# Rework of the norm statistics: squares folded on the Vector engine before a one-column matmul, LN sums started per conv block, norm steps rescheduled, Pool constants moved earlier

A Trainium2 kernel in raw Bass, reviewed for correctness before it was run.

## The reference

~~~python
import jax, jax.numpy as jnp
from jax import lax
import numpy as np
D_MODEL = 1024
BATCH = 1
SEQ = 1024
DEPTH = 2
DEC_BATCH = 8
DEC_SEQ = 16
PAST_LEN = 512
CHUNK = 64
N_LEFT_CHUNKS = 8
BAND_PAST = N_LEFT_CHUNKS * CHUNK
A_HEADS = 8
A_HEAD_DIM = 64
A_WIDTH = A_HEADS * A_HEAD_DIM
MAX_REL = 128
B_WIDTH = D_MODEL - A_WIDTH
CONV_WIDTH = 31
C_HEADS = 8
C_KEY_DIM = 128
C_VAL_DIM = D_MODEL // C_HEADS
C_WIDTH = C_HEADS * C_VAL_DIM
D_FF = ((8 * D_MODEL // 3 + 255) // 256) * 256
N_EVEN = (DEPTH + 1) // 2
N_ODD = DEPTH // 2
EPS = 1e-6
NEG = -1e30
kernel_name = "hybrid_chunk_stream_encoder_step"
def rmsnorm(x, g):
    xf = x.astype(jnp.float32)
    y = xf * lax.rsqrt(jnp.mean(xf * xf, axis=-1, keepdims=True) + EPS)
    return (y * g.astype(jnp.float32)).astype(x.dtype)
def layernorm(x, g, b):
    xf = x.astype(jnp.float32)
    mu = jnp.mean(xf, axis=-1, keepdims=True)
    var = jnp.mean(jnp.square(xf - mu), axis=-1, keepdims=True)
    y = (xf - mu) * lax.rsqrt(var + EPS)
    return (y * g.astype(jnp.float32) + b.astype(jnp.float32)).astype(x.dtype)
def rel_bias_lookup(rel_bias, rel):
    return rel_bias[:, jnp.clip(rel, -MAX_REL, MAX_REL) + MAX_REL].astype(jnp.float32)
def band_attention_prompt(q, k, v, rel_bias):
    Bsz, T, H, Dh = q.shape
    nc = T // CHUNK
    band = BAND_PAST + CHUNK
    kp = jnp.pad(k, ((0, 0), (BAND_PAST, 0), (0, 0), (0, 0)))
    vp = jnp.pad(v, ((0, 0), (BAND_PAST, 0), (0, 0), (0, 0)))
    qc = q.reshape(Bsz, nc, CHUNK, H, Dh).swapaxes(0, 1)
    offs_q = jnp.arange(CHUNK)
    offs_k = jnp.arange(band)
    bias = rel_bias_lookup(rel_bias, offs_q[:, None] + BAND_PAST - offs_k[None, :])
    scale = A_HEAD_DIM ** -0.5
    def one_chunk(args):
        c, qb = args
        start = c * CHUNK
        kb = lax.dynamic_slice_in_dim(kp, start, band, axis=1)
        vb = lax.dynamic_slice_in_dim(vp, start, band, axis=1)
        valid = (start - BAND_PAST + offs_k) >= 0
        s = jnp.einsum('bqhd,bkhd->bhqk', qb, kb).astype(jnp.float32) * scale + bias[None]
        s = jnp.where(valid[None, None, None, :], s, NEG)
        p = jax.nn.softmax(s, axis=-1).astype(vb.dtype)
        return jnp.einsum('bhqk,bkhd->bqhd', p, vb)
    out = lax.map(one_chunk, (jnp.arange(nc), qc))
    return out.swapaxes(0, 1).reshape(Bsz, T, H, Dh)
def band_attention_sample(q, k_new, v_new, k_cache, v_cache, rel_bias):
    W = k_cache.shape[1]
    L = q.shape[1]
    k = jnp.concatenate([k_cache.astype(k_new.dtype), k_new], axis=1)
    v = jnp.concatenate([v_cache.astype(v_new.dtype), v_new], axis=1)
    rel = (W + jnp.arange(L))[:, None] - jnp.arange(W + L)[None, :]
    bias = rel_bias_lookup(rel_bias, rel)
    s = jnp.einsum('bqhd,bkhd->bhqk', q, k).astype(jnp.float32) * (A_HEAD_DIM ** -0.5) + bias[None]
    p = jax.nn.softmax(s, axis=-1).astype(v.dtype)
    return jnp.einsum('bhqk,bkhd->bqhd', p, v)
def conv_module(pre_glu, conv_hist, conv_w, conv_b, ln_g, ln_b):
    a, g = jnp.split(pre_glu, 2, axis=-1)
    u = a * jax.nn.sigmoid(g)
    u_ext = jnp.concatenate([conv_hist.astype(u.dtype), u], axis=1)
    y = lax.conv_general_dilated(u_ext, conv_w[:, None, :].astype(u.dtype), window_strides=(1,),
                                 padding='VALID', dimension_numbers=('NWC', 'WIO', 'NWC'),
                                 feature_group_count=B_WIDTH) + conv_b
    y = jax.nn.silu(layernorm(y, ln_g, ln_b))
    return y, u_ext[:, -(CONV_WIDTH - 1):]
def mixer_ab(h, k_cache, v_cache, conv_hist, w_in, rel_bias, conv_w, conv_b, ln_g, ln_b, w_out):
    Bsz, T, _ = h.shape
    z = h @ w_in
    q = z[..., :A_WIDTH].reshape(Bsz, T, A_HEADS, A_HEAD_DIM)
    k = z[..., A_WIDTH:2 * A_WIDTH].reshape(Bsz, T, A_HEADS, A_HEAD_DIM)
    v = z[..., 2 * A_WIDTH:3 * A_WIDTH].reshape(Bsz, T, A_HEADS, A_HEAD_DIM)
    pre_glu = z[..., 3 * A_WIDTH:]
    if k_cache is None:
        att = band_attention_prompt(q, k, v, rel_bias)
        keep = min(BAND_PAST, T)
        new_k, new_v = k[:, T - keep:], v[:, T - keep:]
        conv_hist = jnp.zeros((Bsz, CONV_WIDTH - 1, B_WIDTH), h.dtype)
    else:
        att = band_attention_sample(q, k, v, k_cache, v_cache, rel_bias)
        new_k, new_v = k, v
    conv_out, new_hist = conv_module(pre_glu, conv_hist, conv_w, conv_b, ln_g, ln_b)
    out = jnp.concatenate([att.reshape(Bsz, T, A_WIDTH), conv_out], axis=-1) @ w_out
    return out, new_k, new_v, new_hist
def hgrn2_chunk(S, q, k, v, logf):
    L = q.shape[1]
    G = jnp.cumsum(logf, axis=1)
    causal = jnp.tril(jnp.ones((L, L), dtype=bool))
    diff = G[:, :, None] - G[:, None, :]
    decay = jnp.exp(jnp.where(causal[None, :, :, None, None], diff, -jnp.inf))
    A = jnp.einsum('bthk,bshk,btshk->bhts', q, k, decay)
    o = jnp.einsum('bhts,bshv->bthv', A, v) + jnp.einsum('bthk,bhkv->bthv', q * jnp.exp(G), S)
    GL = G[:, -1]
    kd = k * jnp.exp(GL[:, None] - G)
    S_new = jnp.exp(GL)[..., None] * S + jnp.einsum('bshk,bshv->bhkv', kd, v)
    return S_new, o
def mixer_c(h, S0, w_in, lb, gn_g, w_out):
    Bsz, T, _ = h.shape
    z = h @ w_in
    qx, fx, ix, gx = jnp.split(z, 4, axis=-1)
    hk = (Bsz, T, C_HEADS, C_KEY_DIM)
    q = qx.reshape(hk).astype(jnp.float32)
    f = lb + (1.0 - lb) * jax.nn.sigmoid(fx.reshape(hk).astype(jnp.float32))
    logf = jnp.log(f)
    k = 1.0 - f
    v = ix.reshape(Bsz, T, C_HEADS, C_VAL_DIM).astype(jnp.float32)
    if S0 is None:
        nc = T // CHUNK
        def to_chunks(a):
            return a.reshape(Bsz, nc, CHUNK, *a.shape[2:]).swapaxes(0, 1)
        def step(S, xs):
            qc, kc, vc, lc = xs
            return hgrn2_chunk(S, qc, kc, vc, lc)
        S_init = jnp.zeros((Bsz, C_HEADS, C_KEY_DIM, C_VAL_DIM), jnp.float32)
        S, o = lax.scan(step, S_init, (to_chunks(q), to_chunks(k), to_chunks(v), to_chunks(logf)))
        o = o.swapaxes(0, 1).reshape(Bsz, T, C_HEADS, C_VAL_DIM)
    else:
        S, o = hgrn2_chunk(S0.astype(jnp.float32), q, k, v, logf)
    o = rmsnorm(o, gn_g).reshape(Bsz, T, C_WIDTH).astype(h.dtype) * jax.nn.silu(gx)
    return o @ w_out, S.astype(h.dtype)
def swiglu(h, w_in, w_out):
    a, b = jnp.split(h @ w_in, 2, axis=-1)
    return (jax.nn.silu(a) * b) @ w_out
def setup_inputs(seed: int = 0) -> dict:
    key = jax.random.key(seed)
    ks = jax.random.split(key, 24)
    f32 = jnp.float32
    nrm = lambda k, shp, s: jax.random.normal(k, shp, f32) * s
    wa = min(BAND_PAST, PAST_LEN)
    return {
        "x_prompt": nrm(ks[0], (BATCH, SEQ, D_MODEL), 1.0),
        "x_sample": nrm(ks[1], (DEC_BATCH, DEC_SEQ, D_MODEL), 1.0),
        "cache_a_k": nrm(ks[2], (N_EVEN, DEC_BATCH, wa, A_HEADS, A_HEAD_DIM), 1.0),
        "cache_a_v": nrm(ks[3], (N_EVEN, DEC_BATCH, wa, A_HEADS, A_HEAD_DIM), 1.0),
        "state_conv": nrm(ks[4], (N_EVEN, DEC_BATCH, CONV_WIDTH - 1, B_WIDTH), 0.5),
        "state_hgrn": nrm(ks[5], (N_ODD, DEC_BATCH, C_HEADS, C_KEY_DIM, C_VAL_DIM), 0.5),
        "attn_norm": 1.0 + nrm(ks[6], (DEPTH, D_MODEL), 0.02),
        "ffn_norm": 1.0 + nrm(ks[7], (DEPTH, D_MODEL), 0.02),
        "final_norm": 1.0 + nrm(ks[8], (D_MODEL,), 0.02),
        "w_in_ab": nrm(ks[9], (N_EVEN, D_MODEL, 3 * A_WIDTH + 2 * B_WIDTH), D_MODEL ** -0.5),
        "rel_bias": nrm(ks[10], (N_EVEN, A_HEADS, 2 * MAX_REL + 1), 0.1),
        "conv_w": nrm(ks[11], (N_EVEN, CONV_WIDTH, B_WIDTH), CONV_WIDTH ** -0.5),
        "conv_b": nrm(ks[12], (N_EVEN, B_WIDTH), 0.02),
        "conv_ln_g": 1.0 + nrm(ks[13], (N_EVEN, B_WIDTH), 0.02),
        "conv_ln_b": nrm(ks[14], (N_EVEN, B_WIDTH), 0.02),
        "w_out_ab": nrm(ks[15], (N_EVEN, D_MODEL, D_MODEL), D_MODEL ** -0.5),
        "w_in_c": nrm(ks[16], (N_ODD, D_MODEL, 4 * C_WIDTH), D_MODEL ** -0.5),
        "lower_bounds": nrm(ks[17], (DEPTH, C_HEADS * C_KEY_DIM), 1.0),
        "c_norm_g": 1.0 + nrm(ks[18], (N_ODD, C_VAL_DIM), 0.02),
        "w_out_c": nrm(ks[19], (N_ODD, C_WIDTH, D_MODEL), C_WIDTH ** -0.5),
        "ffn_w_in": nrm(ks[20], (DEPTH, D_MODEL, 2 * D_FF), D_MODEL ** -0.5),
        "ffn_w_out": nrm(ks[21], (DEPTH, D_FF, D_MODEL), D_FF ** -0.5),
    }
def reference(x_prompt, x_sample, cache_a_k, cache_a_v, state_conv, state_hgrn,
              attn_norm, ffn_norm, final_norm, w_in_ab, rel_bias, conv_w, conv_b,
              conv_ln_g, conv_ln_b, w_out_ab, w_in_c, lower_bounds, c_norm_g, w_out_c,
              ffn_w_in, ffn_w_out):
    lb_all = jnp.cumsum(jax.nn.softmax(lower_bounds.astype(jnp.float32), axis=0), axis=0)
    lb_all = lb_all - lb_all[0]
    yp, ys = x_prompt, x_sample
    akp, avp, cvp, hgp = [], [], [], []
    aks, avs, cvs, hgs = [], [], [], []
    for li in range(DEPTH):
        hp = rmsnorm(yp, attn_norm[li])
        hs = rmsnorm(ys, attn_norm[li])
        if li % 2 == 0:
            e = li // 2
            wts = (w_in_ab[e], rel_bias[e], conv_w[e], conv_b[e], conv_ln_g[e], conv_ln_b[e], w_out_ab[e])
            mp, kp_, vp_, cp_ = mixer_ab(hp, None, None, None, *wts)
            ms, ks_, vs_, cs_ = mixer_ab(hs, cache_a_k[e], cache_a_v[e], state_conv[e], *wts)
            akp.append(kp_); avp.append(vp_); cvp.append(cp_)
            aks.append(ks_); avs.append(vs_); cvs.append(cs_)
        else:
            o = li // 2
            lb = lb_all[li].reshape(C_HEADS, C_KEY_DIM)
            mp, sp_ = mixer_c(hp, None, w_in_c[o], lb, c_norm_g[o], w_out_c[o])
            ms, ss_ = mixer_c(hs, state_hgrn[o], w_in_c[o], lb, c_norm_g[o], w_out_c[o])
            hgp.append(sp_); hgs.append(ss_)
        yp = yp + mp
        ys = ys + ms
        yp = yp + swiglu(rmsnorm(yp, ffn_norm[li]), ffn_w_in[li], ffn_w_out[li])
        ys = ys + swiglu(rmsnorm(ys, ffn_norm[li]), ffn_w_in[li], ffn_w_out[li])
    y_prompt = rmsnorm(yp, final_norm)
    y_sample = rmsnorm(ys, final_norm)
    return (y_prompt, y_sample,
            jnp.stack(akp), jnp.stack(avp), jnp.stack(cvp), jnp.stack(hgp),
            jnp.stack(aks), jnp.stack(avs), jnp.stack(cvs), jnp.stack(hgs))
_drawn_inputs = setup_inputs
def setup_inputs(seed=0):
    import zlib
    import numpy as np
    out = dict(_drawn_inputs(seed))
    spreads = {}
    factors = {'final_norm': 8.944,
     'rel_bias': 6.801,
     'conv_ln_g': 3.891,
     'conv_ln_b': 3.675,
     'c_norm_g': 21.923,
     'ffn_norm': 3.581}
    for name, (base, spread) in spreads.items():
        noise = np.random.default_rng([zlib.crc32(name.encode()), seed]).standard_normal(out[name].shape)
        drawn = base * np.exp(spread * noise) if base else spread * noise
        out[name] = __import__('jax').numpy.asarray(drawn.astype(out[name].dtype))
    for name, factor in factors.items():
        out[name] = (out[name] * factor).astype(out[name].dtype)
    return out
~~~

## The kernel before

This version passed the check below.

Parts that the change does not touch are left out, as marked.

~~~python
import numpy as np
from contextlib import ExitStack
import concourse.bass as bass
from concourse import mybir
F32 = mybir.dt.float32
F32R = mybir.dt.float32r
I32 = mybir.dt.int32
U8 = mybir.dt.uint8
ALU = mybir.AluOpType
ACT = mybir.ActivationFunctionType
AX = mybir.AxisListType
P = 128
D = 1024
KT = D // P
SEQ = 1024
NB = 8
NS = 16
TOK = SEQ + NB * NS
NT = TOK // P
PT_TILES = SEQ // P
TH = 384
N3 = TOK // TH
TPT = TH // P
AH, AD = 8, 64
AW = AH * AD
AB = AW // P
CACHE = 512
CW = 31
HIST = CW - 1
CH = 8
FF = 2816
FJ = FF // P
NCH = FJ // 2
EPS = 1e-6
NEG = -1e30
LEVELS = 7
SLEVELS = 4
SMALL = dict(cw=(0, AB * CW), cb=(124, AB), lg=(128, AB), lb=(132, AB), gain=(136, 5 * KT),
             low=(176, 2 * CH), gn=(192, 1))
NSMALL = 193
class Tally:
    def __init__(self):
        self.base, self.now, self.step, self.i = {}, {}, {}, None
    def __call__(self, name):
        n = self.base.get(name, 0) + self.now.get(name, 0)
        if self.i is not None and self.step.get(name, 0):
            return self.i * self.step[name] + n
# ... lines 48 to 50 left out
    def enter(self, i, **step):
        for k, v in self.now.items():
            self.base[k] = self.base.get(k, 0) + v
        self.now, self.step, self.i = {}, step, i
    def leave(self, times):
        assert {k: v for k, v in self.now.items() if v} == {k: v for k, v in self.step.items() if v}, (self.now, self.step)
        for k, v in self.step.items():
            self.base[k] = self.base.get(k, 0) + v * times
        self.now, self.step, self.i = {}, {}, None
def need(eng, sem, value):
# ... lines 61 to 63 left out
def encoder(nc, x_t, w_ab, w_oab, w_c, w_oc, w_fi, w_fo, small_d, rel_d, kc_d, vc_d, hist_d, state_d,
            y_o, k_o, v_o, cvp_o, cvs_o, hgp_o, hgs_o):
    with ExitStack() as ctx:
        sb = lambda name, shape, dt=F32: ctx.enter_context(nc.sbuf_tensor(name, shape, dt))
        sem = lambda name: ctx.enter_context(nc.semaphore(name))
        X = sb("X", [P, KT, TOK])
        HAH = sb("HAH", [P, AB, TOK], F32R)
        HAL = sb("HAL", [P, AB, TOK], F32R)
        with nc.sbuf_tensor("CACHES", [P, KT * TOK], F32) as CACHES:
            pass
        HBH = sb("HBH", [P, AB, TOK], F32R)
        HBL = sb("HBL", [P, AB, TOK], F32R)
        WR = sb("WR", [P, 3, D])
        WH = sb("WH", [P, 3, D], F32R)
        WL = sb("WL", [P, 3, D], F32R)
        small = sb("small", [P, NSMALL])
        ident = sb("ident", [P, P])
        ones = sb("ones", [P, P])
        lvl_mask = sb("lvl_mask", [P, LEVELS, P], U8)
        low = sb("low", [P, 6, CH])
        parity_i = sb("parity_i", [P, 3], I32)
        parity = sb("parity", [P, 2])
        rt = sb("rt", [P, 16])
        ri = sb("ri", [P, 16])
        nmax = sb("nmax", [P, 2])
        rmax = sb("rmax", [P, 2])
        psum_ = sb("psum_", [P, 4])
        rsum = sb("rsum", [P, 2])
        late = sb("late", [1, P])
        minus = sb("minus", [1, 64])
        eps = sb("eps", [P, 1])
        rq = sb("rq", [P, N3 * TPT])
        with ExitStack() as c2:
            s2 = lambda name, shape, dt=F32: c2.enter_context(nc.sbuf_tensor(name, shape, dt))
            HF1 = s2("HF1", [P, KT, TH])
            s2("norm_gap", [P, 6 * TOK - KT * TH])
            HF0 = s2("HF0", [P, KT, TH])
            SQ = s2("SQ", [P, KT, TH])
            DG = s2("DG", [P, TPT, P])
            DP = s2("DP", [P, TPT, P])
        with ExitStack() as c2:
            s2 = lambda name, shape, dt=F32: c2.enter_context(nc.sbuf_tensor(name, shape, dt))
            VTOK = s2("VTOK", [P, NT, AW])
            Y = s2("Y", [P, AB, TOK])
            with ExitStack() as c3:
                s3 = lambda name, shape, dt=F32: c3.enter_context(nc.sbuf_tensor(name, shape, dt))
                EV = s3("EV", [P, N3, TH])
                UP = s3("UP", [P, HIST + SEQ])
                US = s3("US", [P, AB, NB, HIST + NS])
                CO = s3("CO", [P, AB, HIST])
            BT = s2("BT", [P, AH, 2 * P])
            with ExitStack() as c3:
                s3 = lambda name, shape, dt=F32: c3.enter_context(nc.sbuf_tensor(name, shape, dt))
                LSQ = s3("LSQ", [P, AB, TH])
                LDG = s3("LDG", [P, TPT, P])
            PR = s2("PR", [P, 2, 5 * P])
            PRT = s2("PRT", [P, 2, 5 * P])
            BS = s2("BS", [P, P + NS])
        with ExitStack() as c2:
            s2 = lambda name, shape, dt=F32: c2.enter_context(nc.sbuf_tensor(name, shape, dt))
            UH = s2("UH", [P, 2, 2, TOK], F32R)
            UL = s2("UL", [P, 2, 2, TOK], F32R)
            SG = s2("SG", [P, N3, TH])
            UF = s2("UF", [P, N3, TH])
        with ExitStack() as c2:
            s2 = lambda name, shape, dt=F32: c2.enter_context(nc.sbuf_tensor(name, shape, dt))
            FG = s2("FG", [P, 2, TOK])
            QC = s2("QC", [P, 2, TOK])
            VC = s2("VC", [P, 2, NT, P])
            KC = s2("KC", [P, TOK])
            AM = s2("AM", [P, NT, P])
            TA = s2("TA", [P, TOK // 2])
            TB = s2("TB", [P, TOK // 4])
            TS = s2("TS", [P, 2 * NB])
            KD = s2("KD", [P, NT, P])
            VT = s2("VT", [P, N3, TH])
            S0 = s2("S0", [P, NB, P])
            SS = s2("SS", [P, PT_TILES, P])
            VM = s2("VM", [P, 2, P])
        PS = ctx.enter_context(nc.psum_tensor("PS", [P, 8, 512], F32))
        PSF = PS[:, :, :].rearrange("p b n -> p (b n)")
        xd = nc.dram_tensor("x_spill", [P, KT * TOK], F32).ap()
        padded = nc.dram_tensor("rel_padded", [AH, 512], F32)
        skewed = nc.dram_tensor("rel_skewed", [P, AH, 512], F32)
        KCA = CACHES[:, 0:4096].rearrange("p (s f n) -> p s f n", s=2, f=AB)
        VCA = CACHES[:, 4096:8192].rearrange("p (s f n) -> p s f n", s=2, f=AB)
        QB = CACHES[:, 8192:9216].rearrange("p (s f n) -> p s f n", s=2, f=AB)
        QT = lambda b: X[:, b, :]
        KTT = lambda b: X[:, AB + b, :]
# ... lines 153 to 159 left out
        third = lambda n: slice(n * TH, (n + 1) * TH)
        tile = lambda t: slice(t * P, (t + 1) * P)
        s_in = [sem(f"s_in{n}") for n in range(N3)]
        s_small = sem("s_small")
# ... lines 164 to 166 left out
        s_bt = sem("s_bt")
        s_bias = sem("s_bias")
        s_const = sem("s_const")
        s_dc = sem("s_dc")
        s_raw = [sem(f"s_raw{i}") for i in range(3)]
        s_hi = sem("s_hi")
        s_lo = [sem(f"s_lo{i}") for i in range(3)]
        s_sq = sem("s_sq")
        s_ms = sem("s_ms")
        s_pk = sem("s_pk")
        s_rt = sem("s_rt")
        s_dg = sem("s_dg")
        s_rb = sem("s_rb")
        s_hf = sem("s_hf")
        s_hhi = sem("s_hhi")
        s_hlo = sem("s_hlo")
        s_full = {k: sem(f"s_full_{k}") for k in ("g", "a", "q", "k", "v", "vt")}
        s_got = {k: sem(f"s_got_{k}") for k in ("g", "a", "q", "k", "v", "vt")}
        s_cv = sem("s_cv")
        s_co = sem("s_co")
        s_kc = [sem(f"s_kc{i}") for i in range(2)]
# ... lines 188 to 268 left out
        def sync_program(sp):
            T = Tally()
# ... lines 271 to 273 left out
            def ab(j, first=False):
                for slot, m in ((0, 16), (1, 12), (2, 0), (0, 4), (1, 8)):
                    if first and m == 12:
                        sp.wait_ge(s_rel, 32)
                    if first and m == 0:
                        sp.wait_ge(s_const, N_CONST)
                    if first and m == 4:
                        sp.wait_ge(s_hlo, 2 * N3)
# ... lines 282 to 338 left out
        N_CONST = 4 + 5 * LEVELS
        X_AB = N3 * KT
        XC_START = X_AB + NCH * KT * N3
        X_C = XC_START + N3 * KT
        X_END = X_C + NCH * KT * N3
        H_AB = 2 * N3
        H_ABO = H_AB + N3
        H_F0 = H_ABO + 2 * N3
        H_C = H_F0 + 2 * N3
        H_CO = H_C + 2 * N3
        H_F1 = H_CO + 2 * N3
        HF_END = 11 * N3
        def pool_program(pool):
            rel = WR[0:AH, 1, 0:P + 257]
            pool.dma_start(rel[:, P:], rel_d).then_inc(s_rel, 16)
            pool.wait_ge(s_rel, 16)
            pool.tensor_copy(rel[:, 0:P], rel[:, P:P + 1].to_broadcast([AH, P])).then_inc(s_pad, 1)
            pool.wait_ge(s_pad, 1)
            pool.dma_start(padded.ap()[:, 0:P + 257], rel).then_inc(s_rel, 16)
            pool.wait_ge(s_rel, 32)
            pool.dma_start(skewed.ap()[:, :, 0:P + 257],
                           bass.AP(tensor=padded, offset=0, ap=[[0, P], [512, AH], [1, P + 257]])).then_inc(s_rel, 16)
            pool.memset(ident[:, :], 0.0).then_inc(s_const, 1)
            pool.memset(ones[:, :], 1.0).then_inc(s_const, 1)
            pool.wait_ge(s_const, 2)
            pool.affine_select(out=ident[:, :], in_=ident[:, :], compare_op=ALU.not_equal, fill=1.0,
                               base=0, pattern=[[-1, P]], channel_multiplier=1).then_inc(s_const, 1)
            pool.iota(parity_i[:, 0:1], pattern=[[0, 1]], base=0, channel_multiplier=1).then_inc(s_const, 1)
            mf = WR[:, 2, 0:P]
            n = 4
            for lv in range(LEVELS):
                w = 1 << lv
                nb = P // (2 * w)
                pool.memset(mf, 0.0).then_inc(s_const, 1)
                n += 1
                pool.wait_ge(s_const, n)
                right = mf.rearrange("p (b two w) -> p b two w", two=2, w=w)[:, :, 1, :]
                pool.memset(right, 1.0).then_inc(s_const, 1)
                n += 1
                pool.wait_ge(s_const, n)
                for base, st, cm in ((0, -2 * w, 1), (w - 1, 2 * w, -1)):
                    pool.affine_select(out=right, in_=right, compare_op=ALU.is_ge, fill=0.0, base=base,
                                       pattern=[[st, nb], [0, w]], channel_multiplier=cm).then_inc(s_const, 1)
                    n += 1
                    pool.wait_ge(s_const, n)
                pool.tensor_copy(lvl_mask[:, lv, :], mf).then_inc(s_const, 1)
                n += 1
                pool.wait_ge(s_const, n)
            pool.wait_ge(s_rel, 48)
            pool.wait_ge(s_cv, 2 * CW * AB)
            pool.wait_ge(s_co, AB)
            pool.dma_start(cvp_o, CO[:, :, :]).then_inc(s_outc, 16)
# ... lines 391 to 412 left out
        def product(out, slot, n):
            mm = None
            for k in range(KT):
                wh, wl = WH[:, slot, tile(k)], WL[:, slot, tile(k)]
                nc.tensor.matmul(out, wh, hh(k, third(n)), start=(k == 0), stop=False)
                nc.tensor.matmul(out, wh, hl(k, third(n)), start=False, stop=False)
                mm = nc.tensor.matmul(out, wl, hh(k, third(n)), start=False, stop=(k == KT - 1))
            return mm
        def norm_act(act, T, x_done, cut=None, final=False):
            def squares(n):
                if x_done is None:
                    act.wait_ge(s_in[n], 16)
                else:
                    act.wait_ge(s_x, x_done(n))
                need(act, s_ms, T("ms"))
                for half in range(2):
                    ks = slice(half * AB, (half + 1) * AB)
                    act.activation(SQ[:, ks, :], X[:, ks, third(n)], ACT.Square).then_inc(s_sq, 1)
                T.add("ms")
            def root(n):
                T.add("pk")
                act.wait_ge(s_pk, T("pk"))
                act.activation(rt[:, 3 * n:3 * n + 3], rq[:, 3 * n:3 * n + 3], ACT.Sqrt,
                               bias=eps[:, 0:1], scale=1.0 / D).then_inc(s_rt, 1)
            def hi(n):
                if final:
                    return
                hf = HF1 if n % 2 else HF0
                for half, out in ((0, HAH), (1, HBH)):
                    T.add("hf")
                    act.wait_ge(s_hf, T("hf"))
                    act.activation(out[:, :, third(n)], hf[:, half * AB:(half + 1) * AB, :], ACT.Copy).then_inc(s_hhi, 1)
            squares(0)
            root(0)
            squares(1)
            hi(0)
            if cut:
                cut()
            squares(2)
            root(1)
            hi(1)
            root(2)
            hi(2)
        def rms_sums(pe, T, n):
            T.add("sq", 2)
            pe.wait_ge(s_sq, T("sq"))
            for k in range(KT):
                mm = nc.tensor.matmul(PS[:, n, 0:TH], ones[:, :], SQ[:, k, :], start=(k == 0), stop=(k == KT - 1))
            mm.then_inc(s_ms, 1)
        def rms_cast(pe, T, n):
            T.add("dg")
            pe.wait_ge(s_dg, T("dg"))
            nc.tensor.matmul(PS[:, n, 0:TH], ones[:, :], DG[:, :, :].rearrange("p a b -> p (a b)"),
                             start=True, stop=True).then_inc(s_rb, 1)
        def norm_pe(pe, T, begun=False, final=False):
            if not begun:
                rms_sums(pe, T, 0)
                rms_cast(pe, T, 0)
            rms_sums(pe, T, 1)
            rms_cast(pe, T, 1)
            rms_sums(pe, T, 2)
            if final:
                rms_cast(pe, T, 2)
        def normed(pe, T, base):
            def ready(n):
                if n == 1:
                    rms_cast(pe, T, 2)
                pe.wait_ge(s_hlo, base + 2 * (n + 1))
            return ready
        def rms_pick(dve, T, n):
            dve.wait_ge(s_ms, T("ms") + 1)
            T.add("ms")
            need(dve, s_pk, T("pk"))
            link(dve, T, dve.tensor_tensor(DP[:, :, :], PS[:, n, 0:TH].rearrange("p (a b) -> p a b", b=P),
                                           ident[:, :].unsqueeze(1).to_broadcast([P, TPT, P]), ALU.mult))
            dve.tensor_reduce(rq[:, 3 * n:3 * n + 3], DP[:, :, :], AX.X, ALU.add).then_inc(s_pk, 1)
            T.add("pk")
        def rms_diag(dve, T, n):
            T.add("rt")
            dve.wait_ge(s_rt, T("rt"))
            need(dve, s_rb, T("rb"))
            link(dve, T, dve.reciprocal(ri[:, 3 * n:3 * n + 3], rt[:, 3 * n:3 * n + 3]))
            dve.tensor_tensor(DG[:, :, :], ident[:, :].unsqueeze(1).to_broadcast([P, TPT, P]),
                              ri[:, 3 * n:3 * n + 3].unsqueeze(2).to_broadcast([P, TPT, P]),
                              ALU.mult).then_inc(s_dg, 1)
        def rms_scale(dve, T, n, gain, final):
# ... lines 499 to 508 left out
            hf = HF1 if n % 2 else HF0
            for half, hi, lo in ((0, HAH, HAL), (1, HBH, HBL)):
                T.add("hhi")
                dve.wait_ge(s_hhi, T("hhi"))
                dve.tensor_tensor(lo[:, :, third(n)], hf[:, half * AB:(half + 1) * AB, :],
                                  hi[:, :, third(n)].bitcast(F32), ALU.subtract).then_inc(s_hlo, 1)
                T.add("hlo")
        def norm_dve(dve, T, gain, begun=False, cut=None, final=False):
            if not begun:
                rms_pick(dve, T, 0)
                rms_diag(dve, T, 0)
                rms_scale(dve, T, 0, gain, final)
            if not final:
                rms_lo(dve, T, 0)
            if cut:
                cut()
            rms_pick(dve, T, 1)
            rms_diag(dve, T, 1)
            rms_scale(dve, T, 1, gain, final)
            rms_pick(dve, T, 2)
            if not final:
                rms_lo(dve, T, 1)
            rms_diag(dve, T, 2)
            if not final:
                dve.wait_ge(s_hlo, T("hlo") - 2)
            rms_scale(dve, T, 2, gain, final)
            if not final:
                rms_lo(dve, T, 2)
        def link(dve, T, ins):
            T.add("dc")
            ins.then_inc(s_dc, 1)
# ... lines 540 to 593 left out
        def ffn_pe(pe, T, ready):
# ... lines 595 to 609 left out
            def out_product(m, n, out, par, slots):
                T.add("x")
                for kk in range(2):
                    wh, wl = WH[:, slots[kk], tile(m)], WL[:, slots[kk], tile(m)]
                    uh, ul = UH[:, par, kk, third(n)], UL[:, par, kk, third(n)]
                    nc.tensor.matmul(out, wh, uh, start=(kk == 0), stop=False)
# ... lines 616 to 631 left out
                w_out(0)
                w_in(False)
                w_out(1)
                T.leave(NCH // 2)
            for slot in (0, 1):
                have(pe, T, slot)
            T.add("u", 2 * N3)
            need(pe, s_ul, T("u"))
            for n, m, out in last_output():
                if (n, m) == (1, KT // 2):
                    rms_sums(pe, T, 0)
                if (n, m) == (2, 0):
                    rms_cast(pe, T, 0)
                need(pe, s_x, T("x") - 4)
                out_product(m, n, out, 0, (0, 1))
        def ffn_act(act, T):
            def w_in(par, first=False):
                for j in range(2):
                    if j == 0:
                        cut_hi(act, T, 1, (s_xo, T("x")))
                    elif first:
# ... lines 653 to 685 left out
        def ffn_dve(dve, T, gain, final):
# ... lines 687 to 720 left out
            with dve.Fori(0, NCH // 2) as i:
                T.enter(i, hi=12, u=4 * N3, x=2 * KT * N3)
                w_in(1)
                w_out()
                w_in(0)
                w_out()
                T.leave(NCH // 2)
            cut_lo(dve, T, 1)
            for n, m, out in last_output():
                if (n, m) == (1, KT // 2):
                    rms_pick(dve, T, 0)
                if (n, m) == (2, 0):
                    rms_diag(dve, T, 0)
                if (n, m) == (2, KT // 2):
                    rms_scale(dve, T, 0, gain, final)
                T.add("x")
                need(dve, s_xo, T("x"))
                xs = X[:, m, third(n)]
                dve.tensor_tensor(xs, xs, out, ALU.add).then_inc(s_x, 1)
        def ab_pe(pe, T):
            def step(ready=None):
                for name, slot, bank, prev, sem_prev in (
                        ("g", 0, 0, "v", s_got["v"]), ("a", 1, 3, "k", s_got["k"]), ("q", 2, 0, "g", s_got["g"]),
# ... lines 744 to 755 left out
            def turn(n):
                j3 = T("vt")
                need(pe, s_got["v"], j3 + n + 1)
                need(pe, s_got["vt"], j3 + (0, -1, 1)[n])
                for tt in range(TPT):
                    mm = nc.tensor.transpose(PS[:, 6 + n % 2, tile(tt)], EV[:, n, tile(tt)], ident[:, :])
                mm.then_inc(s_full["vt"], 1)
            step(normed(pe, T, 0))
# ... lines 764 to 797 left out
        def ab_dve(dve, T):
            def conv(j, a, b):
                for t in range(a, b):
                    for part in range(2):
                        if part == 0:
                            src, out = UP[:, t:t + SEQ], Y[:, j, 0:SEQ]
                        else:
                            src = US[:, j, :, t:t + NS]
                            out = Y[:, j, SEQ:TOK].rearrange("p (b s) -> p b s", b=NB)
                        w = sm("cw", j * CW + t)
                        if t == 0:
                            ins = dve.tensor_scalar(out, src, w, sm("cb", j), ALU.mult, ALU.add)
                        else:
                            need(dve, s_cv, T("cv") - 1)
                            ins = dve.scalar_tensor_tensor(out=out, in0=src, scalar=w, in1=out, op0=ALU.mult, op1=ALU.add)
                        ins.then_inc(s_cv, 1)
                        T.add("cv")
            def step(j):
# ... lines 816 to 818 left out
                need(dve, s_co, T("co"))
                need(dve, s_cv, T("cv"))
                for n in range(N3):
                    need(dve, s_full["a"], three + n + 1)
# ... lines 823 to 845 left out
            dve.memset(UP[:, 0:HIST], 0.0).then_inc(s_dc, 1)
            T.add("dc")
            dve.wait_ge(s_dc, T("dc"))
            step(0)
            with dve.Fori(0, AB - 1) as i:
                T.enter(i, hi=5, j3=N3, co=1, cv=2 * CW)
                step(i + 1)
                T.leave(AB - 1)
        def ln_pe(pe, T):
            pe.wait_ge(s_cv, 2 * CW * AB)
            for k in ("a", "q", "k", "v", "vt"):
                pe.wait_ge(s_got[k], N3 * AB)
            for n in range(N3):
                for j in range(AB):
                    mm = nc.tensor.matmul(PS[:, n, 0:TH], ones[:, :], Y[:, j, third(n)], start=(j == 0), stop=(j == AB - 1))
                mm.then_inc(s_ms, 1)
            for n in range(N3):
                T.add("sq", 1)
                pe.wait_ge(s_sq, T("sq"))
                for tt in range(TPT):
                    for j in range(AB):
                        mm = nc.tensor.matmul(PS[:, 7, 3 * n + tt:3 * n + tt + 1], LSQ[:, j, tile(tt)], ones[:, 0:1],
                                              start=(j == 0), stop=(j == AB - 1))
                mm.then_inc(s_ms, 1)
                T.add("dg")
                pe.wait_ge(s_dg, T("dg"))
                nc.tensor.matmul(PS[:, 4 + n, 0:TH], ones[:, :], LDG[:, :, :].rearrange("p a b -> p (a b)"), start=True, stop=True).then_inc(s_rb, 1)
        def ln_dve(dve, T):
            T.add("ms", 2 * N3)
            dve.wait_ge(s_ms, T_MS + N3)
            for n in range(N3):
                for j in range(AB):
                    y = Y[:, j, third(n)]
                    ins = dve.scalar_tensor_tensor(out=y, in0=PS[:, n, 0:TH], scalar=-1.0 / AW, in1=y, op0=ALU.mult, op1=ALU.add)
                ins.then_inc(s_yc, 1)
            for n in range(N3):
                T.add("rt")
                dve.wait_ge(s_rt, T("rt"))
                dve.wait_ge(s_rb, T("rb"))
                link(dve, T, dve.reciprocal(ri[:, 3 * n:3 * n + 3], rt[:, 3 * n:3 * n + 3]))
                dve.tensor_tensor(LDG[:, :, :], ident[:, :].unsqueeze(1).to_broadcast([P, TPT, P]),
                                  ri[:, 3 * n:3 * n + 3].unsqueeze(2).to_broadcast([P, TPT, P]), ALU.mult).then_inc(s_dg, 1)
                T.add("rb")
                dve.wait_ge(s_rb, T("rb"))
                y = Y[:, :, third(n)]
                dve.tensor_tensor(y, y, PS[:, 4 + n, 0:TH].unsqueeze(1).to_broadcast([P, AB, TH]), ALU.mult).then_inc(s_yc, 1)
        def ln_act(act, T):
            act.wait_ge(s_outc, 32)
            T.add("ms", N3)
            for n in range(N3):
                act.wait_ge(s_yc, n + 1)
                need(act, s_ms, T("ms"))
                act.activation(LSQ[:, :, :], Y[:, :, third(n)], ACT.Square).then_inc(s_sq, 1)
                T.add("ms")
                act.wait_ge(s_ms, T("ms"))
                act.activation(rt[:, 3 * n:3 * n + 3], PS[:, 7, 3 * n:3 * n + 3], ACT.Sqrt,
                               bias=eps[:, 0:1], scale=1.0 / AW).then_inc(s_rt, 1)
            for n in range(N3):
# ... lines 904 to 909 left out
        ITEMS = NB + PT_TILES * AH
# ... lines 911 to 916 left out
        def att_pe(pe, T):
            def scores(s):
# ... lines 919 to 933 left out
                r = slice(64 * (h % 2), 64 * (h % 2) + 64)
                q = X[r, h // 2, tile(t)]
                for lo, hi in ((5 - nk, min(4, 5)), (4, 5)):
                    if lo == hi:
# ... lines 938 to 947 left out
            def turn(s):
# ... lines 949 to 952 left out
                for c in tiles:
                    mm = nc.tensor.transpose(PSF[:, 2048 + c * P:2048 + (c + 1) * P], PR[:, s % 2, tile(c)], ident[:, :])
                mm.then_inc(s_pt, 1)
            def values(s):
                pe.wait_ge(s_ptc, s + 1)
                if s < NB:
                    pe.wait_ge(s_vc[s % 2], 16 * (s // 2 + 1))
                    for f in range(AB):
                        out = PS[:, 6 + f // 2, (f % 2) * 256 + s * 32:(f % 2) * 256 + s * 32 + 32]
                        for c in range(5):
                            v = VCA[:, s % 2, c, tile(f)] if c < 4 else VTOK[:, NT - 1, tile(f)]
                            mm = nc.tensor.matmul(out, v, PRT[:, s % 2, c * P + 32 * f:c * P + 32 * f + 32],
                                                  start=(c == 0), stop=(c == 4))
# ... lines 966 to 970 left out
                for c in range(5 - nk, 5):
                    mm = nc.tensor.matmul(PS[64 * (h % 2):64 * (h % 2) + 64, 6 + t % 2, tile(h // 2)],
                                          VTOK[:, t - 4 + c, h * AD:(h + 1) * AD], PRT[:, s % 2, tile(c)],
                                          start=(c == 5 - nk), stop=(c == 4))
                mm.then_inc(s_o, 1)
# ... lines 976 to 987 left out
        def att_act(act, T):
# ... lines 989 to 1017 left out
            def rows(t):
                act.wait_ge(s_o, NB + AH * (t + 1))
                act.activation(HAH[:, :, tile(t)], PS[:, 6 + t % 2, :].rearrange("p (f n) -> p f n", f=AB), ACT.Copy).then_inc(s_ahi, 1)
            for s in range(ITEMS + 1):
                if s < ITEMS:
# ... lines 1023 to 1036 left out
        def att_dve(dve, T):
            dve.wait_ge(s_bt, 16 * (1 + AH))
            dve.tensor_copy(rt[:, 8:9], BS[:, 0:1])
            link(dve, T, dve.tensor_copy(rt[:, 0:AH], BT[:, :, 0]))
            link(dve, T, dve.tensor_tensor(BT[:, :, :], BT[:, :, :], rt[:, 0:AH].unsqueeze(2).to_broadcast([P, AH, 2 * P]),
                                           ALU.subtract))
            dve.tensor_scalar(BT[0:64, :, P + 64:2 * P], BT[0:64, :, P + 64:2 * P], NEG, None, ALU.add).then_inc(s_bias, 1)
            dve.tensor_scalar(BS[:, :], BS[:, :], rt[:, 8:9], None, ALU.subtract).then_inc(s_bias, 1)
            for b in range(2):
                dve.memset(QB[:, b, :, :], 0.0).then_inc(s_bias, 1)
# ... lines 1047 to 1062 left out
            def maximum(s):
# ... lines 1064 to 1069 left out
                else:
# ... lines 1071 to 1073 left out
                    cols = slice((5 - nk) * P, 5 * P)
                link(dve, T, dve.tensor_tensor(score(s, near), score(s, near), table, ALU.add))
                link(dve, T, dve.tensor_reduce(rmax[:, s % 2:s % 2 + 1], score(s, cols), AX.X, ALU.max))
                dve.tensor_scalar(nmax[:, s % 2:s % 2 + 1], rmax[:, s % 2:s % 2 + 1], -1.0, None, ALU.mult).then_inc(s_nm, 1)
            def normalise(s):
# ... lines 1079 to 1082 left out
                if s < NB:
                    if s >= 2:
                        link(dve, T, dve.memset(PR[:, s % 2, CACHE + NS * (s - 2):CACHE + NS * (s - 1)], 0.0))
                    link(dve, T, dve.tensor_tensor(rsum[:, 0:1], total, psum_[:, o + 1:o + 2], ALU.add))
                    total = rsum[:, 0:1]
                else:
                    cols = slice((5 - item(s)[2]) * P, 5 * P)
                link(dve, T, dve.reciprocal(rsum[:, 1:2], total))
                pr = PR[:, s % 2, cols]
                dve.tensor_scalar(pr, pr, rsum[:, 1:2], None, ALU.mult).then_inc(s_pn, 1)
            def rows(t):
                dve.wait_ge(s_ahi, 4 + t + 1)
                dve.tensor_tensor(HAL[:, :, tile(t)], PS[:, 6 + t % 2, :].rearrange("p (f n) -> p f n", f=AB),
                                  HAH[:, :, tile(t)].bitcast(F32), ALU.subtract).then_inc(s_alo, 1)
            def sample_lo():
                dve.wait_ge(s_ahi, 4)
# ... lines 1099 to 1123 left out
        C_ORDER = [(k, n) for k in "fqvg" for n in range(N3)]
        C_SLOT = dict(f=0, q=1, v=2, g=1)
        C_LAST = {(k, n): C_ORDER[i - 2] for i, (k, n) in enumerate(C_ORDER)}
        def level_tiles(lv, n):
            hi = NT if lv <= SLEVELS else PT_TILES
            return range(TPT * n, min(TPT * n + TPT, hi))
        def state_bank(b):
            return PS[:, 6 + b // 2 % 2, tile(2 * (b // 4) + b % 2)]
        def c_pe(pe, T):
            def proj(k, n, p, ready):
# ... lines 1134 to 1141 left out
            def vturn(n, p):
# ... lines 1143 to 1145 left out
                if n == 0:
                    need(pe, s_cr, T("hgrn"))
                for tt in range(TPT):
                    mm = nc.tensor.transpose(PS[:, 2, tile(tt)], VT[:, n, tile(tt)], ident[:, :])
                mm.then_inc(s_vt, 1)
            def level(lv, p):
                T.add("up")
                need(pe, s_up, T("up"))
                for n in range(N3):
# ... lines 1155 to 1159 left out
                    for t in level_tiles(lv, n):
                        mm = nc.tensor.matmul(PS[:, 3 + n, tile(t % TPT)], KC[:, tile(t)], QC[:, p, tile(t)],
                                              start=True, stop=True)
                    mm.then_inc(s_lv, 1)
            def kturn(n):
                T.add("kt")
                need(pe, s_up, T("up") + 1)
                need(pe, s_mg, T("mg") - 2 + n)
                for tt in range(TPT):
                    mm = nc.tensor.transpose(PS[:, 3 + n, tile(tt)], KC[:, tile(TPT * n + tt)], ident[:, :])
                mm.then_inc(s_kt, 1)
            def states(p):
                need(pe, s_kd, T("kt"))
                need(pe, s_sn, T("hgrn") * NB)
                for c in range(PT_TILES):
                    mm = nc.tensor.matmul(PS[:, 6 + c // 4, tile(c % 4)], KD[:, c, :], VC[:, p, c, :], start=True, stop=True)
                mm.then_inc(s_st, 1)
            def sample_states():
# ... lines 1178 to 1187 left out
            def outputs(n, p):
                if n == 0:
                    need(pe, s_mg, T("mg"))
                    need(pe, s_ss, (T("hgrn") + 1) * PT_TILES)
                    need(pe, s_s0, (T("hgrn") + 1) * 16)
                for t in range(TPT * n, TPT * n + TPT):
                    out = PS[:, 3 + n, tile(t % TPT)]
                    mm = nc.tensor.matmul(out, VC[:, p, t, :], AM[:, t, :], start=True, stop=(t in (0, PT_TILES)))
                    if 0 < t < PT_TILES:
                        mm = nc.tensor.matmul(out, SS[:, t - 1, :], QC[:, p, tile(t)], start=False, stop=True)
                    if t == PT_TILES:
                        for b in range(NB):
# ... lines 1200 to 1203 left out
            def norm_sums():
                need(pe, s_oq, T("hgrn") * N3 + N3)
                need(pe, s_vk, T("vk"))
                for t in range(NT):
                    mm = nc.tensor.matmul(PS[:, 2, TH + t:TH + t + 1], AM[:, t, :], ones[:, 0:1], start=True, stop=True)
                mm.then_inc(s_cm, 1)
            def norm_cast():
                need(pe, s_cd, T("hgrn") + 1)
                need(pe, s_og, T("hgrn") * N3 + N3)
                for n in range(N3):
                    mm = nc.tensor.matmul(PS[:, 3 + n, 0:TH], ones[:, :],
                                          KD[:, TPT * n:TPT * n + TPT, :].rearrange("p a b -> p (a b)"), start=True, stop=True)
                    mm.then_inc(s_cb, 1)
            def step(pp, hp, ready=None):
# ... lines 1218 to 1253 left out
        def c_act(act, T):
# ... lines 1255 to 1287 left out
            def square(n):
                need(act, s_oc, T("hgrn") * N3 + n + 1)
                act.activation(AM[:, TPT * n:TPT * n + TPT, :], PS[:, 3 + n, 0:TH].rearrange("p (a b) -> p a b", b=P),
                               ACT.Square).then_inc(s_oq, 1)
            def root():
                need(act, s_cm, T("hgrn") + 1)
                act.activation(rt[:, 0:NT], PS[:, 2, TH:TH + NT], ACT.Sqrt, bias=eps[:, 0:1], scale=1.0 / P).then_inc(s_cr, 1)
            def load_state(h):
                need(act, s_hgs, T("hgrn") * 16)
# ... lines 1297 to 1336 left out
        def c_dve(dve, T):
# ... lines 1338 to 1414 left out
            def diagonal():
                need(dve, s_cr, T("hgrn") + 1)
                link(dve, T, dve.reciprocal(ri[:, 0:NT], rt[:, 0:NT]))
                dve.tensor_tensor(KD[:, :, :], ident[:, :].unsqueeze(1).to_broadcast([P, NT, P]),
                                  ri[:, 0:NT].unsqueeze(2).to_broadcast([P, NT, P]), ALU.mult).then_inc(s_cd, 1)
            def finish(h):
                for n in range(N3):
# ... lines 1422 to 1474 left out
        T_MS = N3
# ... lines 1476 to 1483 left out
        def _(pe):
            T = Tally()
            pe.wait_ge(s_const, 3)
            norm_pe(pe, T)
            ab_pe(pe, T)
            ln_pe(pe, T)
            att_pe(pe, T)
            def both(n):
                pe.wait_ge(s_hlo, H_AB + n + 1)
                pe.wait_ge(s_alo, 4 + min(TPT * (n + 1), PT_TILES))
            proj_pe(pe, T, both)
            norm_pe(pe, T)
# ... lines 1496 to 1503 left out
        def _(act):
            T = Tally()
# ... lines 1506 to 1529 left out
        def _(dve):
            T = Tally()
            dve.memset(eps[:, :], EPS).then_inc(s_low, 1)
            dve.wait_ge(s_small, 16)
            dve.wait_ge(s_const, 4)
            link(dve, T, dve.tensor_scalar(parity_i[:, 1:2], parity_i[:, 0:1], 4, 1, ALU.logical_shift_right, ALU.bitwise_and))
            link(dve, T, dve.tensor_copy(parity[:, 1:2], parity_i[:, 1:2]))
# ... lines 1537 to 1560 left out
def kernel(x_prompt, x_sample, cache_a_k, cache_a_v, state_conv, state_hgrn, attn_norm, ffn_norm, final_norm,
# ... lines 1562 to 1592 left out
    args = [nc.dram_tensor(k + "_in", v.shape, F32, kind="ExternalInput").ap() for k, v in ins.items()]
    args += [nc.dram_tensor(k + "_out", s, F32, kind="ExternalOutput").ap() for k, s in outs.items()]
# ... lines 1595 to 1607 left out
~~~

## The change

The sum of squares for each RMS norm was built by eight wide matmuls against ones, then picked off a diagonal by the Vector engine. Now the Vector engine folds the feature blocks of `SQ` in place, and three one-column matmuls put the per-token sums directly on partitions, where ScalarE takes the root straight from PSUM. The layer norm uses the same fold, and its mean matmuls start per conv block instead of waiting for the whole convolution. `DP`, `rq` and `s_pk` go away, and the identity and ones are built right after the first DMA of the bias chain is issued, before the rest of that chain.

~~~diff
--- before.py
+++ after.py
@@ -91,17 +91,15 @@
         rsum = sb("rsum", [P, 2])
         late = sb("late", [1, P])
         minus = sb("minus", [1, 64])
         eps = sb("eps", [P, 1])
-        rq = sb("rq", [P, N3 * TPT])
         with ExitStack() as c2:
             s2 = lambda name, shape, dt=F32: c2.enter_context(nc.sbuf_tensor(name, shape, dt))
             HF1 = s2("HF1", [P, KT, TH])
             s2("norm_gap", [P, 6 * TOK - KT * TH])
             HF0 = s2("HF0", [P, KT, TH])
             SQ = s2("SQ", [P, KT, TH])
             DG = s2("DG", [P, TPT, P])
-            DP = s2("DP", [P, TPT, P])
         with ExitStack() as c2:
             s2 = lambda name, shape, dt=F32: c2.enter_context(nc.sbuf_tensor(name, shape, dt))
             VTOK = s2("VTOK", [P, NT, AW])
             Y = s2("Y", [P, AB, TOK])
@@ -172,9 +170,9 @@
         s_hi = sem("s_hi")
         s_lo = [sem(f"s_lo{i}") for i in range(3)]
         s_sq = sem("s_sq")
         s_ms = sem("s_ms")
-        s_pk = sem("s_pk")
+        s_ps = sem("s_ps")
         s_rt = sem("s_rt")
         s_dg = sem("s_dg")
         s_rb = sem("s_rb")
         s_hf = sem("s_hf")
@@ -350,21 +348,21 @@
         HF_END = 11 * N3
         def pool_program(pool):
             rel = WR[0:AH, 1, 0:P + 257]
             pool.dma_start(rel[:, P:], rel_d).then_inc(s_rel, 16)
+            pool.memset(ident[:, :], 0.0).then_inc(s_const, 1)
+            pool.memset(ones[:, :], 1.0).then_inc(s_const, 1)
+            pool.wait_ge(s_const, 2)
+            pool.affine_select(out=ident[:, :], in_=ident[:, :], compare_op=ALU.not_equal, fill=1.0,
+                               base=0, pattern=[[-1, P]], channel_multiplier=1).then_inc(s_const, 1)
+            pool.iota(parity_i[:, 0:1], pattern=[[0, 1]], base=0, channel_multiplier=1).then_inc(s_const, 1)
             pool.wait_ge(s_rel, 16)
             pool.tensor_copy(rel[:, 0:P], rel[:, P:P + 1].to_broadcast([AH, P])).then_inc(s_pad, 1)
             pool.wait_ge(s_pad, 1)
             pool.dma_start(padded.ap()[:, 0:P + 257], rel).then_inc(s_rel, 16)
             pool.wait_ge(s_rel, 32)
             pool.dma_start(skewed.ap()[:, :, 0:P + 257],
                            bass.AP(tensor=padded, offset=0, ap=[[0, P], [512, AH], [1, P + 257]])).then_inc(s_rel, 16)
-            pool.memset(ident[:, :], 0.0).then_inc(s_const, 1)
-            pool.memset(ones[:, :], 1.0).then_inc(s_const, 1)
-            pool.wait_ge(s_const, 2)
-            pool.affine_select(out=ident[:, :], in_=ident[:, :], compare_op=ALU.not_equal, fill=1.0,
-                               base=0, pattern=[[-1, P]], channel_multiplier=1).then_inc(s_const, 1)
-            pool.iota(parity_i[:, 0:1], pattern=[[0, 1]], base=0, channel_multiplier=1).then_inc(s_const, 1)
             mf = WR[:, 2, 0:P]
             n = 4
             for lv in range(LEVELS):
                 w = 1 << lv
@@ -429,11 +427,10 @@
                     ks = slice(half * AB, (half + 1) * AB)
                     act.activation(SQ[:, ks, :], X[:, ks, third(n)], ACT.Square).then_inc(s_sq, 1)
                 T.add("ms")
             def root(n):
-                T.add("pk")
-                act.wait_ge(s_pk, T("pk"))
-                act.activation(rt[:, 3 * n:3 * n + 3], rq[:, 3 * n:3 * n + 3], ACT.Sqrt,
+                act.wait_ge(s_ms, T("ms"))
+                act.activation(rt[:, 3 * n:3 * n + 3], PS[:, n, TH:TH + TPT], ACT.Sqrt,
                                bias=eps[:, 0:1], scale=1.0 / D).then_inc(s_rt, 1)
             def hi(n):
                 if final:
                     return
@@ -447,18 +444,18 @@
             squares(1)
             hi(0)
             if cut:
                 cut()
+            root(1)
             squares(2)
-            root(1)
             hi(1)
             root(2)
             hi(2)
         def rms_sums(pe, T, n):
-            T.add("sq", 2)
-            pe.wait_ge(s_sq, T("sq"))
-            for k in range(KT):
-                mm = nc.tensor.matmul(PS[:, n, 0:TH], ones[:, :], SQ[:, k, :], start=(k == 0), stop=(k == KT - 1))
+            T.add("ps")
+            pe.wait_ge(s_ps, T("ps"))
+            for tt in range(TPT):
+                mm = nc.tensor.matmul(PS[:, n, TH + tt:TH + tt + 1], SQ[:, 0, tile(tt)], ones[:, 0:1], start=True, stop=True)
             mm.then_inc(s_ms, 1)
         def rms_cast(pe, T, n):
             T.add("dg")
             pe.wait_ge(s_dg, T("dg"))
@@ -469,25 +466,29 @@
                 rms_sums(pe, T, 0)
                 rms_cast(pe, T, 0)
             rms_sums(pe, T, 1)
             rms_cast(pe, T, 1)
-            rms_sums(pe, T, 2)
             if final:
+                rms_sums(pe, T, 2)
                 rms_cast(pe, T, 2)
         def normed(pe, T, base):
             def ready(n):
                 if n == 1:
+                    rms_sums(pe, T, 2)
                     rms_cast(pe, T, 2)
                 pe.wait_ge(s_hlo, base + 2 * (n + 1))
             return ready
-        def rms_pick(dve, T, n):
-            dve.wait_ge(s_ms, T("ms") + 1)
-            T.add("ms")
-            need(dve, s_pk, T("pk"))
-            link(dve, T, dve.tensor_tensor(DP[:, :, :], PS[:, n, 0:TH].rearrange("p (a b) -> p a b", b=P),
-                                           ident[:, :].unsqueeze(1).to_broadcast([P, TPT, P]), ALU.mult))
-            dve.tensor_reduce(rq[:, 3 * n:3 * n + 3], DP[:, :, :], AX.X, ALU.add).then_inc(s_pk, 1)
-            T.add("pk")
+        def fold(dve, T, sq, blocks, thirds):
+            T.add("sq", thirds)
+            dve.wait_ge(s_sq, T("sq"))
+            while blocks > 1:
+                blocks //= 2
+                ins = dve.tensor_tensor(sq[:, 0:blocks, :], sq[:, 0:blocks, :], sq[:, blocks:2 * blocks, :], ALU.add)
+                if blocks > 1:
+                    link(dve, T, ins)
+            ins.then_inc(s_ps, 1)
+        def rms_fold(dve, T):
+            fold(dve, T, SQ, KT, 2)
         def rms_diag(dve, T, n):
             T.add("rt")
             dve.wait_ge(s_rt, T("rt"))
             need(dve, s_rb, T("rb"))
@@ -514,19 +515,19 @@
                                   hi[:, :, third(n)].bitcast(F32), ALU.subtract).then_inc(s_hlo, 1)
                 T.add("hlo")
         def norm_dve(dve, T, gain, begun=False, cut=None, final=False):
             if not begun:
-                rms_pick(dve, T, 0)
+                rms_fold(dve, T)
                 rms_diag(dve, T, 0)
+                rms_fold(dve, T)
                 rms_scale(dve, T, 0, gain, final)
             if not final:
                 rms_lo(dve, T, 0)
             if cut:
                 cut()
-            rms_pick(dve, T, 1)
             rms_diag(dve, T, 1)
             rms_scale(dve, T, 1, gain, final)
-            rms_pick(dve, T, 2)
+            rms_fold(dve, T)
             if not final:
                 rms_lo(dve, T, 1)
             rms_diag(dve, T, 2)
             if not final:
@@ -637,11 +638,11 @@
                 have(pe, T, slot)
             T.add("u", 2 * N3)
             need(pe, s_ul, T("u"))
             for n, m, out in last_output():
-                if (n, m) == (1, KT // 2):
+                if (n, m) == (1, 7):
                     rms_sums(pe, T, 0)
-                if (n, m) == (2, 0):
+                if (n, m) == (2, 2):
                     rms_cast(pe, T, 0)
                 need(pe, s_x, T("x") - 4)
                 out_product(m, n, out, 0, (0, 1))
         def ffn_act(act, T):
@@ -726,13 +727,15 @@
                 w_out()
                 T.leave(NCH // 2)
             cut_lo(dve, T, 1)
             for n, m, out in last_output():
-                if (n, m) == (1, KT // 2):
-                    rms_pick(dve, T, 0)
-                if (n, m) == (2, 0):
+                if (n, m) == (1, 4):
+                    rms_fold(dve, T)
+                if (n, m) == (2, 1):
                     rms_diag(dve, T, 0)
-                if (n, m) == (2, KT // 2):
+                if (n, m) == (2, 4):
+                    rms_fold(dve, T)
+                if (n, m) == (2, 5):
                     rms_scale(dve, T, 0, gain, final)
                 T.add("x")
                 need(dve, s_xo, T("x"))
                 xs = X[:, m, third(n)]
@@ -851,41 +854,45 @@
                 T.enter(i, hi=5, j3=N3, co=1, cv=2 * CW)
                 step(i + 1)
                 T.leave(AB - 1)
         def ln_pe(pe, T):
-            pe.wait_ge(s_cv, 2 * CW * AB)
             for k in ("a", "q", "k", "v", "vt"):
                 pe.wait_ge(s_got[k], N3 * AB)
+            for j in range(AB):
+                pe.wait_ge(s_cv, 2 * CW * (j + 1))
+                for n in range(N3):
+                    mm = nc.tensor.matmul(PS[:, n, 0:TH], ones[:, :], Y[:, j, third(n)], start=(j == 0), stop=(j == AB - 1))
+                    if j == AB - 1:
+                        mm.then_inc(s_ms, 1)
             for n in range(N3):
-                for j in range(AB):
-                    mm = nc.tensor.matmul(PS[:, n, 0:TH], ones[:, :], Y[:, j, third(n)], start=(j == 0), stop=(j == AB - 1))
-                mm.then_inc(s_ms, 1)
-            for n in range(N3):
-                T.add("sq", 1)
-                pe.wait_ge(s_sq, T("sq"))
+                T.add("ps", 1)
+                pe.wait_ge(s_ps, T("ps"))
                 for tt in range(TPT):
-                    for j in range(AB):
-                        mm = nc.tensor.matmul(PS[:, 7, 3 * n + tt:3 * n + tt + 1], LSQ[:, j, tile(tt)], ones[:, 0:1],
-                                              start=(j == 0), stop=(j == AB - 1))
+                    mm = nc.tensor.matmul(PS[:, 7, 3 * n + tt:3 * n + tt + 1], LSQ[:, 0, tile(tt)], ones[:, 0:1],
+                                          start=True, stop=True)
                 mm.then_inc(s_ms, 1)
                 T.add("dg")
                 pe.wait_ge(s_dg, T("dg"))
                 nc.tensor.matmul(PS[:, 4 + n, 0:TH], ones[:, :], LDG[:, :, :].rearrange("p a b -> p (a b)"), start=True, stop=True).then_inc(s_rb, 1)
         def ln_dve(dve, T):
-            T.add("ms", 2 * N3)
             dve.wait_ge(s_ms, T_MS + N3)
             for n in range(N3):
                 for j in range(AB):
                     y = Y[:, j, third(n)]
                     ins = dve.scalar_tensor_tensor(out=y, in0=PS[:, n, 0:TH], scalar=-1.0 / AW, in1=y, op0=ALU.mult, op1=ALU.add)
                 ins.then_inc(s_yc, 1)
-            for n in range(N3):
+            def diag(n):
                 T.add("rt")
                 dve.wait_ge(s_rt, T("rt"))
                 dve.wait_ge(s_rb, T("rb"))
                 link(dve, T, dve.reciprocal(ri[:, 3 * n:3 * n + 3], rt[:, 3 * n:3 * n + 3]))
                 dve.tensor_tensor(LDG[:, :, :], ident[:, :].unsqueeze(1).to_broadcast([P, TPT, P]),
                                   ri[:, 3 * n:3 * n + 3].unsqueeze(2).to_broadcast([P, TPT, P]), ALU.mult).then_inc(s_dg, 1)
+            fold(dve, T, LSQ, AB, 1)
+            for n in range(N3):
+                diag(n)
+                if n < N3 - 1:
+                    fold(dve, T, LSQ, AB, 1)
                 T.add("rb")
                 dve.wait_ge(s_rb, T("rb"))
                 y = Y[:, :, third(n)]
                 dve.tensor_tensor(y, y, PS[:, 4 + n, 0:TH].unsqueeze(1).to_broadcast([P, AB, TH]), ALU.mult).then_inc(s_yc, 1)
~~~

## The check

The check is the build for the chip, then a run in the instruction-level simulator with its race detector on. The run must end, and the outputs must be finite and agree with the reference within bounds. The ways it can end:

A. it passes
B. a data race: two accesses to the same memory (SBUF, PSUM or DRAM) that nothing orders, a PSUM bank conflict among them
C. a semaphore race: a wait that different increments can meet, or an increment or clear that is not ordered with a wait and can change what the wait sees
D. deadlock or hang: instructions wait on each other for ever, whether the build finds the cycle, the simulator stops, or the run times out
E. NaN or inf turns up in an output or on the way
F. wrong values: finite, but they differ from the reference by more than the check allows
G. a read of memory that was never written or still holds another tile's data, or an access out of bounds
H. the build refuses the kernel: no space, an operand or instruction that the hardware rules do not allow, or a check of the builder such as low-precision accumulation
I. the chip stops the program with an error

## The review, before the run

**Layout of the new sum.** `matmul(PS[:, n, TH + tt:...], SQ[:, 0, tile(tt)], ones[:, 0:1])` contracts over feature partitions and leaves token p of tile tt on partition p. This is the layout `rq` had, so `rms_diag` and `rms_cast` are unaffected. Columns 384..386 lie inside the 512-column bank, and all 128 partitions are written before ScalarE reads them.

**`SQ`.**
- ScalarE writes it and `fold` waits `s_sq` (two per third). The 8→4→2 steps are linked and the last increments `s_ps`.
- PE waits `s_ps`, reads block 0 and increments `s_ms`. The next `squares` needs `s_ms`, so every reuse is ordered through PE.
- In each in-place add the output equals in0 and in1 is disjoint.

**Counts.**
- Each RMS norm has three folds and three `rms_sums`. When begun, the folds are at (1,4), (2,4) and in `norm_dve`. Otherwise all three are in `norm_dve`.
- LN has three of each, so `s_ps` reaches 3 after the first norm and 6 after LN.
- `s_ms` keeps its totals (3, then 3+3), so `T_MS + N3` = 6 still holds.
- `s_sq` is now tallied on the Vector engine: 6, then 9. None of the new adds fall inside a `Fori`.

**PSUM banks.**
- `root(n)` reads bank n. PE writes that bank again in `rms_cast`, which waits `s_dg`, which follows `s_rt`.
- In the FFN tail, bank 0 already had to be free from (1,4) to the end. The new accesses start at (1,7).
- `rms_sums(2)` in `ready(1)` sits directly before the existing `rms_cast(2)` into bank 2, so that bank was already free there.

**Deadlock, plain norm.**
- ScalarE runs squares0, root0, squares1, hi0, cut, root1, squares2, hi1, root2, hi2.
- The Vector engine runs fold, diag0, fold, scale0, lo0, cut, diag1, scale1, fold, lo1, diag2, scale2, lo2.
- PE runs sums0, cast0, sums1, cast1, product 0, sums2, cast2.
- fold1 needs squares1, which needs sums0 and third 1 of X. squares2 needs sums1, and sums1 needs the earlier fold1.
- sums2 now waits behind product 0, but scale2 already waited for cast2 at that place. No new cycle appears.

**Deadlock, FFN tail.**
- The fold at (1,4) needs third 0 of X, which is finished. PE at (1,7) needs that fold.
- The diagonal at (2,1) needs root0. The cast at (2,2) needs the diagonal.
- The fold at (2,4) needs squares1, hence third 1 of X, finished before (2,0). squares1 comes before hi0, so it does not need scale0 at (2,5).
- PE's `s_x` lag of four leaves it able to reach each place.

**Overlays.** `SQ` starts at float 9984 of the shared area. The last output product reads `UH` and `UL` parity 0, which end at 2304 and 6912, so the folds do not touch them. Removing `rq` shifts all overlays together. `DP` was last in its group.

**LN.**
- `s_cv` rises by 62 per `step(j)`, as `cv=2 * CW` in `T.enter` confirms. `2 * CW * (j + 1)` therefore means block j of `Y` is finished, while later conv writes go to other blocks.
- The three open groups lie in banks 0, 1 and 2, so no `start` clears another group's bits. PE first waits for every evacuation.
- The mean subtraction waits for all three sums.
- `LSQ` is reused after `s_ms`, and `LDG` after `s_rb`.
- Bank 7 sums of the next third follow `s_dg`, hence the previous root read.

**Pool.** The first four `s_const` increments keep their order, so the waits for 3 and 4 and `n = 4` still hold.

**Numerics.** All fp32; only the order of addition changes.

The least trusted place is the FFN tail interleave, because the banks in `last_output` and the hidden waits of the sync program are not shown. The old positions constrain them enough.

A 87%, B 5%, C 1%, D 4%, E 0.5%, F 1.5%, G 0.5%, H 0.4%, I 0.1%

Forecast: A

## The result

The version passed the check.

## Which parts matter

Each of these was run through the same check:

- the change without its part at lines 451 to 475 (from `squares(2)`) of the kernel before: failed with a data race ("RaceCondition: Single-core race (core 0) / READ(SQ) without proper synchronization with prior op WRITE(SQ) which is DVE instruction #12, but this READ is only synchronized with DVE instructions through #7. / Prior Instruction I-10841 : DVE TensorTensor wait:S[s_sq]>=2 out=[dt.float32@SQ_set:[[3072, 128], [1, 1536]]] in=[dt.float32@SQ_set:[[3072, 128], [1, 1536]], dt.float32@SQ_set+1536:[[3072, 128], [1, 1536]]] op=AluOpType.add  update:S[s_dc]++1")
- the change without its part at lines 855 to 888 (from `pe.wait_ge(s_cv, 2 * CW * AB)`) of the kernel before: read memory that it had not written, or went out of bounds ("RuntimeError: Attempt to read data for sbuf tensor LSQ (id: 43) accessed memory that's potentially conflicting with /   - UP (line 107, ")

## Why

**The handover of `SQ`.** `SQ` now has two writers, and the Vector engine reads it as well as PE. ScalarE fills it, the Vector engine folds it in place, and PE reads block 0.
- `fold` waits on `s_sq` and links each add to the next. Only its last add does `ins.then_inc(s_ps, 1)`.
- `rms_sums` waits with `pe.wait_ge(s_ps, T("ps"))`, then increments `s_ms`. The next `squares` needs `s_ms`.

The first partial run decides this place. With the old `rms_sums` back, PE waits on `s_sq` just as the Vector engine does, and nothing orders the two. The detector reported a READ of `SQ` against a DVE TensorTensor that carries `wait:S[s_sq]>=2` and writes 1536 elements. A value of 2 with an output of 4 × 384 is the first 8→4 add of the first norm's first fold.

**The tallies.** PE no longer counts `sq`; it counts `ps`. `ln_pe` had to follow: after the first norm `s_ps` stands at 3, and LN takes it to 6.

The second partial run kept the old LN code. There PE does `T.add("sq", 1)` on a tally that is now 0, so it waits for 1 while `s_sq` already stands at 6. The wait holds nothing back. PE reaches `LSQ` before ScalarE has filled it, and the tool named memory conflicting with `UP`. This fits the layout: counted from the end of `Y`, `LSQ` starts at float 2048 and `UP` covers 1152 to 2206.

**The place of `root(1)`.** `root` now waits for `s_ms` at `T("ms")`, which `squares` raises. Before `squares(2)` that value is base + 2.

Had `root(1)` stayed after `squares(2)`, it would wait for base + 3, the increment of the third `rms_sums`. In PE's code that stands after `rms_cast(1)`, which waits for `rms_diag(dve, T, 1)`, which waits for `root(1)`. That is a closed cycle. The first partial run restored this order too, but its race was reported first; the deadlock by itself was not run.

**PSUM.** The three one-column matmuls into `TH` to `TH + 2` each use `start=True`. The Trainium skill's PSUM page says this clears written-bits over the bank, not data. Nothing accumulates there, so the earlier columns keep their sums.

In LN the block loop is now outermost, so three accumulation groups are open together. They lie in banks 0, 1 and 2. Two of them in one bank would have lost partial sums by the same page's rule (not run).

**The earlier LN start.** PE waits for `2 * CW * (j + 1)`: 62, 124, 186, 248. All increments of `s_cv` come from the Vector engine's conv instructions, which run in program order, so increments of a later block cannot stand in for unfinished ones of an earlier block.

**The FFN tail.** The Vector fold stands at (1,4) and PE's sums at (1,7). If `last_output` goes through m within n, PE's sums at (1,3) would have waited for a fold that itself waits for PE's product at (1,3). That placement was not run; the chosen order leaves slack.

**Not settled.** No run isolates the FFN-tail positions, the Pool reordering, the `ready` placement of `rms_sums(pe, T, 2)` or the per-block `s_cv` waits. The banks of `last_output` are in lines left out.

## On a chip

A pass in the simulator gives no run on a chip, where PSUM collisions between engines are neither arbitrated nor stalled; the new ScalarE reads of bank `n` rest on the `s_ms` → `s_rt` → `s_dg` chain in the code. The collision rule is from the Trainium skill's PSUM page; for speed, nothing is shown.

## The review in hindsight

The forecast was right. The deciding steps were the `SQ` chain ("PE waits `s_ps`, reads block 0 and increments `s_ms`") and the count "`s_ps` reaches 3 after the first norm and 6 after LN". The two partial runs, each of which also took back neighbouring lines, broke these two things: the wait on the fold, and the LN tally that had to move from `sq` to `ps`.

One gap is real. The overlay check compared `SQ` only with `UH` and `UL`. `SQ` spans floats 9984 to 13056, while `SG` and `UF` span 9216 to 11520, so they overlap. This is harmless for the change, because ScalarE's squares already wrote there earlier and the folds come after them through `s_sq`. That argument was not given.

Two closing lines were also missing. For the RMS columns, the review did not say why three `start=True` matmuls in one bank keep each other's results. For the per-block LN start, it did not say why a plain count of 62 per block means that block: only the Vector engine's conv instructions raise `s_cv`, in program order.

The deadlock trace placed `root(1)` before `squares(2)` correctly but did not note that the new `s_ms` wait forces this order.

## What to carry to other kernels

When an engine begins to modify a buffer in place between its writer and its reader, the reader must wait for the modifier's last step to finish, not just on the original writer's semaphore; the run with the old `rms_sums` raced on this point. Where a step of the modifier reads or overwrites what an earlier one wrote, as in `fold`, check also that a wait or an explicit drain stands between the two. When a reader's wait moves to a new semaphore, follow its running tally into every later user of the old one: a tally that is no longer advanced can give a wait that is already met, which explains the `LSQ` run. For `start=True` matmuls that share a PSUM bank, check that no other accumulation is open there.
